# A change to a kernel

A Trainium2 kernel in raw Bass. Each change is traced through the code before it is run; then its result is given, and at the end why.

## The inputs

From the reference program:

~~~python
D_MODEL = 1024
BATCH = 1
SEQ = 1024
DEPTH = 1
D_MIX = 2 * D_MODEL
D_POOL = D_MIX // 2
D_MLSTM = D_MIX - D_POOL
POOL_WINDOWS = (2, 4, 8, 16)
N_POOL_GROUPS = len(POOL_WINDOWS)
POOL_GROUP_DIM = D_POOL // N_POOL_GROUPS
N_HEADS = 4
HEAD_DIM = D_MLSTM // N_HEADS
QKV_BLOCK = 4
N_QKV_BLOCKS = D_MLSTM // QKV_BLOCK
CONV_WIDTH = 5
CHUNK = 128
N_DIRS = 2
EPS = 1e-6
NEG_INF = -1e30
D_MIX_2 = D_MODEL
HEAD_DIM_2 = 64
W_A = D_MIX_2 // 4
W_B = D_MIX_2 // 4
W_C = D_MIX_2 - W_A - W_B
N_HEADS_A = W_A // HEAD_DIM_2
N_Q_HEADS = W_C // HEAD_DIM_2
GQA_GROUP = 4
N_KV_HEADS = N_Q_HEADS // GQA_GROUP
KV_W = N_KV_HEADS * HEAD_DIM_2
CONV_WIDTH_2 = 31
CONV_PAD = CONV_WIDTH_2 // 2
WINDOW = 128
BLOCK = 128
N_BUCKETS = 32
MAX_DISTANCE = 128
LN_EPS = 1e-5
NEG_INF_2 = -1e30
DEEPNORM_ALPHA = (2 * DEPTH) ** 0.25
DEEPNORM_BETA = (8 * DEPTH) ** -0.25
SPLITS = (W_A, W_A, W_A,
          W_B, W_B, W_B,
          W_C, KV_W, KV_W, W_C)
_drawn_inputs = setup_inputs
def setup_inputs(seed=0):
    out = dict(first_inputs(seed))
    for name, value in second_inputs(seed + 1).items():
        if name != "x":
            out[name + "_2"] = value
    return out
def setup_inputs(seed=0):
    import zlib
    import numpy as np
    out = dict(_drawn_inputs(seed))
    spreads = {}
    factors = {'conv_b': 3.953,
     'ln_in_b_2': 2.77,
     'gmlp_ln_g_2': 8.0,
     'gmlp_ln_b_2': 53.043,
     'b_spatial_2': 6.273,
     'conv_b_2': 8.0,
     'conv_ln_g_2': 8.0,
     'conv_ln_b_2': 39.963,
     'attn_sink_2': 64.0,
     'rel_bias_2': 5.475,
     'post_ln_b_2': 2.737}
    for name, (base, spread) in spreads.items():
        noise = np.random.default_rng([zlib.crc32(name.encode()), seed]).standard_normal(out[name].shape)
        drawn = base * np.exp(spread * noise) if base else spread * noise
        out[name] = __import__('jax').numpy.asarray(drawn.astype(out[name].dtype))
    for name, factor in factors.items():
        out[name] = (out[name] * factor).astype(out[name].dtype)
    return out
~~~

## The kernel

This version passes the check below. Parts that the changes do not touch are left out, as marked.

~~~python
from contextlib import ExitStack
import numpy as np
import concourse.bass as bass
from concourse import mybir
F32 = mybir.dt.float32
F32R = mybir.dt.float32r
ALU = mybir.AluOpType
ACT = mybir.ActivationFunctionType
AX_X = mybir.AxisListType.X
P = 128
S = 1024
D = 1024
NT = S // P
KT = D // P
HALF = 512
# ... lines 16 to 21 left out
XPAD = S + 2 * PAD
# ... lines 23 to 30 left out
GPAD = S + 2 * PAD2
HD2 = 64
ALPHA = 2.0 ** 0.25
RELS = 512
BAND = 3 * P
# ... lines 36 to 47 left out
def shape_constants():
# ... lines 49 to 54 left out
    for g, w in enumerate(WINDOWS):
        left = (w - 1) // 2
        right = w - 1 - left
        t = np.concatenate([np.arange(8), np.arange(S - 8, S)])
        count = np.minimum(t + right, S - 1) - np.maximum(t - left, 0) + 1
# ... lines 60 to 82 left out
def build(nc, I, out):
# ... lines 84 to 123 left out
    smz_d = nc.dram_tensor("smz", [P, KT, S], F32).ap()
# ... lines 125 to 130 left out
    with ctx:
        def sb(name, shape, dt=F32):
            return ctx.enter_context(nc.sbuf_tensor(name, shape, dt))
        def region(kb4, *groups):
            found = []
            for group in groups:
                with ExitStack() as tmp:
                    found += [tmp.enter_context(nc.sbuf_tensor(n, s, t)) for n, s, t in group]
            sb(f"pad_{groups[0][0][0]}", [P, kb4])
            return found
        def sem(name):
            return ctx.enter_context(nc.semaphore(name))
        wraw = sb("wraw", [P, KT, CW])
# ... lines 144 to 150 stand in the diff
             ("kt0", [P, NT, HD], F32), ("kt1", [P, NT, HD], F32),
             ("v0", [P, NT, AUG], F32), ("v1", [P, NT, AUG], F32),
             ("ST0", [P, NT, P], F32), ("ST1", [P, NT, P], F32), ("Wb", [P, 2, P], F32),
             ("yt1", [P, HALF], F32), ("tmpj", [P, 2, AUG], F32),
             ("smzb", [P, HALF], F32)],
# ... lines 156 to 168 stand in the diff
        cn = Q[:, 3, :].rearrange("p (t c) -> p t c", t=NT)
        gated = [Q[:, q, :].rearrange("p (m s) -> p m s", m=2) for q in range(3)]
        cacc = gated[2]
        def y2(j, part):
            if j < 4:
                return y2a[:, (j + 2) % 4, part, :]
            return (y2b, y2c)[j // 2 - 2][:, j % 2, part, :]
        (_k, vrow, vrow2, junk, relst, hot,
         px, pta, ptb, sz, yr, pw, pwhi, pwlo,
         hst,
         cva, mzs, _m, wgx, gx, gr, ga, wkx, kx, ak,
         hc0, Pm, kwb, bdh, Amat, hc1, Cst, tmpi, yt0, gs, nM, cols,
         rif, rl, rb, r4, rz, rp, rpc, rms8, rn,
         _y, gob, lgb, lbb, sqj,
         kA, kB, vt, qT2, rbias, sp, pT,
         _a, wsr, wsT, sg, bb, bsb,
         pog, pob) = region(
# ... lines 186 to 188 left out
            [("px", [P, 2, XPAD], F32), ("pta", [P, XPAD], F32), ("ptb", [P, XPAD], F32),
             ("sz", [P, 2, S], F32), ("yr", [P, 2, HALF], F32), ("pw", [P, 2, CW], F32),
             ("pwhi", [P, 2, CW], F32R), ("pwlo", [P, 2, CW], F32R)],
            [("hst", [P, NT, HALF], F32)],
            [("cva", [P, 2, S], F32), ("mzs", [P, 2, HALF], F32), ("_m", [P, KT, P], F32),
# ... lines 194 to 205 left out
            [("kA", [P, S], F32), ("kB", [P, S], F32), ("vt", [P, NT, P], F32), ("qT2", [P, 2, S], F32),
             ("rbias", [P, 4, BAND], F32), ("sp", [P, 2, 2, SPW], F32), ("pT", [P, 2, BAND], F32)],
            [("_a", [P, 5 * S], F32), ("wsr", [P, 4, P], F32), ("wsT", [P, 4, P], F32), ("sg", [P, 2, HALF], F32),
# ... lines 209 to 211 left out
        hcs, tmps = (hc0, hc1), (tmpi, tmpj)
        gsum = cva[:, 0, :]
        yts = (yt0, yt1)
# ... lines 215 to 240 left out
        bank = [ctx.enter_context(nc.psum_tensor(f"bank{i}", [P, 512], F32)) for i in range(4)]
        wide = [ctx.enter_context(nc.psum_tensor(f"wide{m}", [P, S], F32)) for m in range(2)]
        bank += [wide[i // 2][:, i % 2 * 512:(i % 2 + 1) * 512] for i in range(4)]
        names = (
# ... lines 245 to 249 left out
            "t_intra t_h t_x2 t_sp t_cv t_vt t_sc t_pt t_pv "
            "v_chain v_vec v_xn v_ulo v_px v_yr v_ylo v_hp v_ga v_glu v_conv v_gs v_r v_rif v_cols v_hw v_C "
            "v_tot v_h v_hn v_y1 v_h2 v_lnv v_nmr v_xh v_x2lo v_bnv v_ln2 v_ug v_sp v_yab v_cv2 v_s v_rc "
            "v_o v_cg v_pT v_y2lo v_r2 v_gain v_out "
            "a_rel a_ss a_sd a_uhi a_px a_mixhi a_sz a_yhi a_um a_c a_mz a_gsum a_r a_hq a_st a_W a_tmp a_t1 "
            "a_ymhi a_ss2 a_x2hi a_q a_av a_wsT a_glu a_k a_f a_cs "
            "a_p a_pT a_cg a_y2hi a_vt a_out "
# ... lines 257 to 269 left out
        GATE_MUL = {16 * h + m + 2: 4 * (h - 1) + i for h in range(1, NH) for m, i in TURN.items()}
        GATE_LOW = {16 * h + m + 3: 4 * (h - 1) + i for h in range(1, NH) for m, i in TURN.items()}
        def feature_tile(w, i):
            return (i % 2, i // 2) if w in (W_POOL, W_BA, W_BB, W_Q1) else (i // 2, i % 2)
        def head_quarter(n):
            return (2 * (n // 4) + n % 2, n % 4 // 2) if n >= 12 else (n // 2, n % 2)
        def yt_last(i):
            return hc0[:, 2 * i:2 * i + 2, :].rearrange("p a b -> p (a b)")
        def smz_last(i):
            return v0[:, :, :].rearrange("p a b -> p (a b)")[:, i * HALF:(i + 1) * HALF]
        def pair(x):
            g, n, p = x // 16, x % 16 // 2, x % 2
            lo = max(0, n - 1)
            return g, n, p, lo, min(NT, n + 2) - lo
# ... lines 284 to 290 stand in the diff
            if n < 8:
                j, hf = n // 2, n % 2
                return gated[1 if j < 2 else 2][:, j % 2, hf * HALF:(hf + 1) * HALF], j, hf
            g, hf, p, _ = piece(n - 8)
            return gated[g][:, p, hf * HALF:(hf + 1) * HALF], 4 + 2 * g + p, hf
        @block.sync
        def _(sp_):
            def wt(w):
                name, c, layout = plan[w]
                if w >= 1:
                    sp_.wait_ge(s["w_lo"], w)
                if layout == "o":
                    k = c // 2 * HALF
                    sp_.dma_start(wraw[:, :, :].rearrange("p (k b) n -> p k (b n)", b=2), sources[name][k:k + HALF, :].rearrange("(k p) n -> p k n", p=P)
# ... lines 305 to 412 left out
            def gate_rows(n):
                dst = smzb[:, :] if n < 12 else smz_last(n - 12)
# ... lines 415 to 417 left out
            def load_h2(t):
                sp_.dma_start(h2[:, t:t + 2, :], hpool_d[:, t:t + 2, :]).then_inc(s[f"l_h{t // 2}"], 16)
# ... lines 420 to 445 left out
            for t in range(NT):
# ... lines 447 to 449 left out
                sp_.dma_start(res_d[:, t, :], h2[:, t, :]).then_inc(s["o_sp0" if t < 3 else "o_sp1"], 16)
# ... lines 451 to 464 left out
            def biases(g, p):
                for i in (2 * p, 2 * p + 1):
                    band = bass.AP(rel_t, (4 * g + i) * P * RELS + P - 1, [[RELS - 1, P], [1, BAND]])
# ... lines 468 to 475 left out
            for p in range(2):
                sp_.wait_ge(s["v_s"], 30 + 2 * p)
# ... lines 478 to 500 left out
        def _(g_):
# ... lines 502 to 514 left out
            g_.memset(px[:, :, PAD + S:XPAD], 0.0).then_inc(s["g_init"], 1)
# ... lines 516 to 559 left out
            def gate_mul(n):
# ... lines 561 to 563 left out
                g_.tensor_tensor(y, y, smzb[:, :], ALU.mult).then_inc(s["g_ymul"], 1)
            def gate_low(n):
# ... lines 566 to 569 left out
                g_.tensor_tensor(ym_lo[:, j, sl], y, ym_hi[:, j, sl].bitcast(F32), ALU.subtract
                                 ).then_inc(s["g_ymlo"], 1)
            def units(h):
                g_.wait_ge(s["a_hq"], 12 * h + 8)
                g_.wait_ge(s["v_cols"], 1)
                for n in range(16 * h, 16 * h + 16):
# ... lines 576 to 581 left out
                    g_.tensor_tensor(Pm[:, n % 2, :], STs[h % 2][:, ck, :], Wb[:, n % 2, :], ALU.mult
# ... lines 583 to 605 left out
            def gain(t, half):
# ... lines 607 to 609 left out
                g_.tensor_tensor(h2[:, t, sl], h2[:, t, sl], gob[:, sl], ALU.mult).then_inc(s["g_gob"], 1)
# ... lines 611 to 619 left out
            g_.memset(glu[:, :, 0:PAD2], 0.0).then_inc(s["g_init"], 1)
            g_.memset(glu[:, :, PAD2 + S:GPAD], 0.0).then_inc(s["g_init"], 1)
# ... lines 622 to 638 left out
            def sinks(x):
                g, _, p, _, _ = pair(x)
                g_.tensor_copy(sp[:, x % 2, :, BAND], nsink[:, 4 * g + 2 * p:4 * g + 2 * p + 2]
                               ).then_inc(s["g_sk"], 1)
            def scale_p(x):
                g, _, _, _, nb = pair(x)
                g_.wait_ge(s["v_rc"], x + 1)
                for i in range(2):
                    row = sp[:, x % 2, i, BAND - nb * P:BAND]
# ... lines 648 to 671 left out
        def _(pe):
            last = {}
            def take(b, name, value):
                if b in last:
                    pe.wait_ge(s[last[b][0]], last[b][1])
                last[b] = (name, value)
                bank_of[name, value] = b
                return bank[b]
            ring, ring_n = [0, 0], [4]
            def ring_g(name, value):
                b = ring[0] % ring_n[0]
                ring[0] += 1
                return take(b, name, value)
            def ring_x(name, value):
                b = 4 + ring[1] % 4
                ring[1] += 1
                return take(b, name, value)
# ... lines 689 to 693 left out
            def group(w, i, hi, lo, name, value, ks=range(KT), ps=None, whole=True, part=0, parts=1):
# ... lines 695 to 705 left out
                for k in ks:
                    if k >= nk:
                        break
                    if layout == "f":
                        mt, nh = feature_tile(w, i)
                        c, t = slice(mt * P, (mt + 1) * P), slice(nh * HALF, (nh + 1) * HALF)
                        mm = three(ps[:, :], ((wh[:, k, c], wl[:, k, c]), (hi[:, k, t], lo[:, k, t])), k, KT)
                    elif layout == "o":
                        j, t = plan[w][1] // 2 * 4 + k, slice(i * P, (i + 1) * P)
                        mm = three(ps[:, :], ((hi(j)[:, t], lo(j)[:, t]), (wh[:, k, :], wl[:, k, :])),
                                   part * nk + k, parts * nk)
                    else:
                        c, t = slice(0, CW), slice(i * P, (i + 1) * P)
                        mm = three(ps[:, 0:CW],
                                   ((hi[:, k, t], lo[:, k, t]), (wh[:, k, c], wl[:, k, c])), k, KT)
# ... lines 721 to 725 left out
            ps = take(7, "v_vec", 1)
            pe.transpose(ps[:, 0:8], vrow[0:8, :], cst[0:8, C_ID:C_ID + 8]).then_inc(s["t_vec"], 1)
            for t in range(4):
                pe.wait_ge(s["v_xn"], t + 1)
                for j in range(KT - 1):
                    ps = bank[j] if t else take(j, "v_ulo", j + 1)
# ... lines 732 to 734 left out
            ps = take(7, "v_ulo", 8)
# ... lines 736 to 744 left out
            for k in range(KT):
# ... lines 746 to 750 left out
                group(0, 0, u_hi, u_lo, "a_px", 1, ks=range(k, k + 1), ps=ps, whole=False)
            group(0, 1, u_hi, u_lo, "a_px", 2)
# ... lines 753 to 756 left out
            for k in range(KT):
                pe.wait_ge(s["v_ulo"], KT + k + 1)
                group(0, 2, u_hi, u_lo, "a_px", 3, ks=range(k, k + 1), ps=ps)
                if k + 3 < KT:
                    turn_x(k + 3)
            for g in range(4):
                for i in range(0 if g else 3, 4):
                    group(2 * g, i, u_hi, u_lo, "a_px", 4 * g + i + 1)
# ... lines 765 to 773 left out
                for i in range(4):
                    group(2 * g + 1, i, u_hi, u_lo, "a_sz", 4 * g + i + 1)
# ... lines 776 to 784 left out
            pool_lo = lambda j: yp_lo[:, j, :]
# ... lines 786 to 793 left out
            for i in range(4):
                group(W_MX, i, u_hi, u_lo, "a_um", i + 1)
            for n in range(3):
                for i in range(4):
                    group(W_MX + n + 1, i, u_hi, u_lo, "a_um", 4 * n + 4 + i + 1)
            for i in range(4):
                group(W_MZ, i, u_hi, u_lo, "a_mz", i + 1)
# ... lines 801 to 803 left out
            for nh in range(2):
                ps = ring_x("a_gsum", nh + 1)
                for j in range(16):
                    q = 32 * (j % 4)
                    src = cc if j < KT else um
# ... lines 809 to 811 left out
            for i in range(4):
                group(W_MZ + 1, i, u_hi, u_lo, "a_mz", 4 + i + 1)
# ... lines 814 to 820 left out
            for i in range(4):
                group(W_MZ + 2, i, u_hi, u_lo, "a_mz", 8 + i + 1)
# ... lines 823 to 829 left out
            for i in range(4):
                group(W_MZ + 3, i, u_hi, u_lo, "a_mz", 12 + i + 1)
            turns, free = [0], [1, 5, 2, 6, 3, 7]
            def fill(name, value):
                turns[0] += 1
                return take(free[turns[0] % len(free)], name, value)
            def headwise(h, i):
                n, i = i // 4, i % 4
                if n == 0:
# ... lines 839 to 842 left out
                    mm = pe.matmul(ps[:, :], Amat[:, 2 * h + m, :], cc[:, 2 * h + m, nh * HALF:(nh + 1) * HALF],
                                   start=True, stop=True)
                else:
# ... lines 846 to 848 left out
                    for b in range(4):
                        t, m = 2 * i + b // 2, b % 2
                        tt = slice(t * P, (t + 1) * P)
                        if n == 1:
                            mm = pe.transpose(ps[:, b * P:(b + 1) * P], cc[:, 2 * h + m, tt], idn)
# ... lines 854 to 857 left out
            def scores(h, b):
                pe.wait_ge(s["a_hq"], 12 * h + 4)
                ps = fill("a_st", 2 * h + b + 1)
                for i in range(4):
                    t = slice((4 * b + i) * P, (4 * b + i + 1) * P)
                    for k in range(2):
                        mm = pe.matmul(ps[:, i * P:(i + 1) * P], cc[:, 2 * h + k, t], qTs[h % 2][:, k, t],
# ... lines 865 to 878 left out
            def units(h):
# ... lines 880 to 882 left out
                for n in range(16 * h, 16 * h + 16):
                    _, p, d, ck, r = unit(n)
                    if p:
                        i = upd_of(h, p - 1, d)
                        pe.wait_ge(s["v_C"], 2 * i + 2)
                        ps = take(0, "a_tmp", i + 1)
# ... lines 889 to 892 left out
                    if h + 1 < NH:
                        for i in FILL.get(n % 16, ()):
# ... lines 895 to 898 left out
                    ps = take(4 + n % 4, "v_h", n + 1)
                    pe.matmul(ps[:, 0:AUG], Pm[:, n % 2, :], v[:, ck, :], start=True, stop=True
                              ).then_inc(s["t_intra"], 1)
                    if p < NT - 1:
                        m = upd_of(h, p, d)
                        pe.wait_ge(s["g_kw"], m + 1)
                        for k in range(2):
                            ps = take(2 + k, "v_C", 2 * m + k + 1)
# ... lines 907 to 917 left out
            ps = take(6, "v_cols", 1)
# ... lines 919 to 926 left out
            m_lo = lambda j: ym_lo[:, j, :]
            pe.wait_ge(s["g_ymlo"], 8)
            for i, (c, t) in enumerate(out_order()[:8]):
                group(W_OM, t, m_hi, m_lo, "v_h2", i + 1)
                for q in {2: (0, 1), 3: (2, 3)}.get(i, ()):
# ... lines 932 to 935 left out
            def turn_x2(n):
# ... lines 937 to 939 left out
                for i in range(4):
                    mm = pe.transpose(ps[:, i * P:(i + 1) * P], h2[:, 4 * hf + i, j * P:(j + 1) * P], idn)
                mm.then_inc(s["t_x2"], 1)
            begun = {}
            for i, (c, t) in enumerate(PAIR):
# ... lines 945 to 948 left out
                for n in {12: (0, 1, 2, 3), 14: (4, 5), 15: (6, 7)}.get(i, ()):
                    turn_x2(n)
            ps = ring_g("a_glu", 1)
            for k in range(KT):
                pe.wait_ge(s["v_x2lo"], k + 1)
                group(W_BA, 0, x2_hi, x2_lo, "a_glu", 1, ks=range(k, k + 1), ps=ps)
            for w, i in X2_GROUPS[1:4]:
                n = x2_count(W_2 + w, i)
                group(W_2 + w, i, x2_hi, x2_lo, "a_glu", n)
# ... lines 958 to 960 left out
            for k in range(KT):
                pe.wait_ge(s["v_x2lo"], KT + k + 1)
                group(W_BA, 2, x2_hi, x2_lo, "a_glu", 5, ks=range(k, k + 1), ps=ps)
                if k + 11 < 16:
                    turn_x2(k + 11)
            for w, i in X2_GROUPS[5:]:
                n = x2_count(W_2 + w, i)
                group(W_2 + w, i, x2_hi, x2_lo, "a_glu", n)
# ... lines 969 to 971 left out
            for i in range(NT):
                group(W_AV, i, x2_hi, x2_lo, "a_av", i + 1)
            pe.wait_ge(s["l_rows2"], 80)
            ps = take(3, "a_wsT", 1)
# ... lines 976 to 978 left out
            for i in range(4):
                group(W_KV, i, x2_hi, x2_lo, "a_k" if i < 2 else "a_vt", i % 2 + 1)
            for i in range(4):
                group(W_Q0, i, x2_hi, x2_lo, "a_q", i + 1)
                if i < 2:
                    pe.wait_ge(s["a_vt"], 2)
                    ps = take(3, "a_vt", 3 + i)
# ... lines 986 to 989 left out
                if i == 2:
                    pe.wait_ge(s["a_wsT"], 1)
                    ps = take(3, "v_sp", 2)
# ... lines 993 to 996 left out
            for i in range(4):
                group(W_AU, i, x2_hi, x2_lo, "a_f", i + 1)
            for i in range(4):
                group(W_AG, i, x2_hi, x2_lo, "a_f", 4 + i + 1)
            pe.wait_ge(s["v_ln2"], NT)
            for n in range(4):
                m, hf = n // 2, n % 2
                ps = take(4 + n, "v_sp", n + 3)
# ... lines 1005 to 1011 left out
            for i in range(4):
                group(W_CG0, i, x2_hi, x2_lo, "a_f", 8 + i + 1)
                if i == 1:
                    pe.wait_ge(s["v_cv2"], 2 * TAPS2)
                    for b in range(4):
                        ps = take(4 + b, "v_ln2", NT + 2 * b + 2)
                        for k in range(4):
                            t, m = 2 * b + k // 2, k % 2
                            mm = pe.transpose(ps[:, k * P:(k + 1) * P], cacc[:, m, t * P:(t + 1) * P], idn)
                        mm.then_inc(s["t_cv"], 1)
            def pair_scores(x):
                g, n, p, lo, nb = pair(x)
                if x in (0, 1, 16, 17, 24, 25):
                    pe.wait_ge(s["a_q"], {0: 4, 1: 4, 16: 5, 17: 6, 24: 7, 25: 8}[x])
# ... lines 1026 to 1032 stand in the diff
                _, _, _, _, nb = pair(x)
                for i in range(2):
                    pe.wait_ge(s["g_nm"], 2 * x + i + 1)
                    ps = take(4 + i, ("a_pT", "v_pT")[i], x + 1)
                    for b in range(nb):
                        mm = pe.transpose(ps[:, b * P:(b + 1) * P],
                                          sp[:, x % 2, i, BAND - (nb - b) * P:BAND - (nb - b - 1) * P], idn)
# ... lines 1040 to 1052 stand in the diff
                if n < 4:
                    w, i, name, value, hi, lo = W_CG1, n, "v_cg", n + 1, x2_hi, x2_lo
                elif n < 8:
                    w, i, name, value, hi, lo = W_Q1, n - 4, "a_q", n + 1, x2_hi, x2_lo
                else:
                    w, i, name, value, hi, lo = W_O2 + (n - 8) // NT, n % NT, "v_r2", n - 7, y2_hi, y2_lo
                if ks[0] == 0:
                    side_bank[n] = take(b, name, value)
                group(w, i, hi, lo, name, value, ks=ks, ps=side_bank[n])
            side_bank = {}
            y2_hi = lambda j: y2(j, 0)
            y2_lo = lambda j: y2(j, 1)
            pe.wait_ge(s["l_kB"], 32)
            pe.wait_ge(s["a_vt"], 4)
            for i in range(2):
                group(W_BG, i, x2_hi, x2_lo, "a_f", 13 + i, ps=take(2 + i, "a_f", 13 + i))
            pe.wait_ge(s["v_ln2"], 2 * NT)
            for n in range(4):
                m, hf = n // 2, n % 2
                ps = take(4 + n, "a_cs", n + 1)
                for k in range(4):
                    mm = pe.transpose(ps[:, k * P:(k + 1) * P], cn[:, 4 * hf + k, m * P:(m + 1) * P], idn)
                mm.then_inc(s["t_cv"], 1)
            for i in range(2, 4):
                group(W_BG, i, x2_hi, x2_lo, "a_f", 13 + i, ps=take(i, "a_f", 13 + i))
            pair_scores(0)
# ... lines 1079 to 1097 stand in the diff
                    pe.wait_ge(s["v_y2lo"], 14)
                if t >= 4:
                    pe.wait_ge(s["v_y2lo"], 16)
# ... lines 1101 to 1108 stand in the diff
        @block.vector
        def _(ve):
            count = [0]
            def mark(ins):
                count[0] += 1
                ins.then_inc(s["v_chain"], 1)
            def chain(ins):
                count[0] += 1
                ins.then_inc(s["v_chain"], 1)
                ve.wait_ge(s["v_chain"], count[0])
            def scale_x(t):
                ve.wait_ge(s["a_sd"], t + 2)
                chain(ve.reciprocal(rs[:, t:t + 1], sd[:, t:t + 1]))
                ve.tensor_scalar(xr[:, t, :], xr[:, t, :], rs[:, t:t + 1], None, ALU.mult
                                 ).then_inc(s["v_xn"], 1)
            def low_u(n):
# ... lines 1125 to 1128 left out
                ve.scalar_tensor_tensor(u_lo[:, j, sl], ps[:, :], VT[:, V_G + j:V_G + j + 1],
                                        u_hi[:, j, sl].bitcast(F32), ALU.mult, ALU.subtract
# ... lines 1131 to 1148 left out
            for g in range(4):
                w = WINDOWS[g]
                left = (w - 1) // 2
                for m in range(2):
# ... lines 1153 to 1160 left out
                    tot = src[:, PAD - left:PAD - left + S]
                    e = C_EDGE + 16 * g
                    chain(ve.tensor_tensor(tot[:, 0:8], tot[:, 0:8], cst[:, e:e + 8], ALU.mult))
                    chain(ve.tensor_tensor(tot[:, S - 8:S], tot[:, S - 8:S], cst[:, e + 8:e + 16], ALU.mult))
                    ve.scalar_tensor_tensor(px[:, m, PAD:PAD + S], tot, 1.0 / w, px[:, m, PAD:PAD + S],
# ... lines 1166 to 1170 left out
                for m in range(2):
                    ve.wait_ge(s["a_mixhi"], 3 * g + m + 2)
                    ve.tensor_tensor(pxlo[:, m, :], px[:, m, PAD:PAD + S], pxhi[:, m, :].bitcast(F32), ALU.subtract
                                     ).then_inc(s["v_px"], 1)
                ve.wait_ge(s["a_sz"], 4 * g + 4)
                for i in range(5):
# ... lines 1177 to 1184 left out
                    if i:
# ... lines 1186 to 1189 left out
                        ve.tensor_tensor(yp_lo[:, 2 * g + dt, sl], yr[:, n % 2, :],
# ... lines 1191 to 1236 left out
            for j in range(KT):
# ... lines 1238 to 1244 left out
                for q in (0, 1, 3, 4):
                    sh = q - mid
                    a0, a1 = max(0, -sh), S - max(0, sh)
# ... lines 1248 to 1321 left out
            def mix_y(h, i):
# ... lines 1323 to 1336 left out
                ve.scalar_tensor_tensor(y, cc[:, jt, nh * HALF:(nh + 1) * HALF], VT[:, V_SK + jt:V_SK + jt + 1], y,
# ... lines 1338 to 1428 left out
            def sum_h(c, t):
# ... lines 1430 to 1434 left out
                r = h2[:, t, c // 2 * HALF:(c // 2 + 1) * HALF]
# ... lines 1436 to 1445 left out
            def half_stats(t, half):
                return ve.bn_stats(bn[:, t, half, :], h2[:, t, half * HALF:(half + 1) * HALF])
            def tile_stats(t):
# ... lines 1449 to 1453 left out
                else:
                    chain(ve.tensor_tensor(h2[:, t, HALF:D], h2[:, t, HALF:D], gob[:, HALF:D], ALU.mult))
# ... lines 1456 to 1458 left out
            def tile_centre(t):
                chain(ve.scalar_tensor_tensor(h2[:, t, :], h2[:, t, :], mv[:, t, 0:1], lgb[:, :],
                                              ALU.subtract, ALU.mult))
            def tile_scale(t):
                ve.wait_ge(s["a_sd"], 1 + NT + NH + t + 1)
                chain(ve.reciprocal(rs[:, t:t + 1], sd[:, t:t + 1]))
                ve.scalar_tensor_tensor(h2[:, t, :], h2[:, t, :], rs[:, t:t + 1], lbb[:, :],
                                        ALU.mult, ALU.add).then_inc(s["v_xh"], 1)
            def low_x2(n):
# ... lines 1468 to 1471 left out
                ve.tensor_tensor(x2_lo[:, j, sl], ps[:, :], x2_hi[:, j, sl].bitcast(F32), ALU.subtract
# ... lines 1473 to 1512 left out
            for n in range(4):
                m, nh = feature_tile(W_BB, n)
                ve.wait_ge(s["a_glu"], x2_count(W_BB, n))
                gsl = glu[:, m, PAD2 + nh * HALF:PAD2 + (nh + 1) * HALF]
# ... lines 1517 to 1519 left out
            def conv2(q0, q1):
                for q in range(q0, q1):
                    for m in range(2):
                        src, acc = glu[:, m, q:q + S], wide[m][:, :]
# ... lines 1524 to 1538 left out
            def low_y2(n):
                src, j, hf = y_tile(n)
                sl = slice(hf * HALF, (hf + 1) * HALF)
                ve.wait_ge(s["a_y2hi"], n + 1)
                ve.tensor_tensor(y2(j, 1)[:, sl], src, y2(j, 0)[:, sl].bitcast(F32), ALU.subtract
                                 ).then_inc(s["v_y2lo"], 1)
# ... lines 1545 to 1559 left out
            for n in range(4):
                m, sl = n // 2, slice(n % 2 * HALF, (n % 2 + 1) * HALF)
                ve.wait_ge(s["a_f"], 4 + n + 1)
                ve.tensor_tensor(gated[1][:, m, sl], gated[1][:, m, sl], agb[:, m, sl], ALU.mult
# ... lines 1564 to 1581 left out
            for n in range(4):
                low_y2(n)
# ... lines 1584 to 1593 left out
            def pair_scores(x):
                g, n, p, _, nb = pair(x)
                off = P if n == 0 else 0
                if n == 0:
                    ve.wait_ge(s[f"l_rb{p}"], 32 * (g + 1))
                for i in range(2):
                    ps = filled(ve, "t_sc", 2 * x + i + 1, "v_s", 2 * x + i + 1)
                    if x >= 2:
                        ve.wait_ge(s["t_pt"], 2 * x + i - 3)
                    h = 4 * g + 2 * p + i
                    ve.tensor_tensor_reduce(sp[:, x % 2, i, BAND - nb * P:BAND], ps[:, 0:nb * P],
                                            rbias[:, 2 * p + i, off:off + nb * P], 1.0, nsink[:, h:h + 1],
                                            ALU.add, ALU.min, nm[:, x % 2, i:i + 1]).then_inc(s["v_s"], 1)
            def row_scale(x):
                ve.wait_ge(s["a_p"], 2 * x + 2)
                ve.reciprocal(rcx[:, x % 2, :], smx[:, x % 2, :]).then_inc(s["v_rc"], 1)
            def gate_out(x):
                g, n, p, _, _ = pair(x)
                if x == 0:
                    ve.wait_ge(s["a_f"], 12)
                if x == 16:
                    ve.wait_ge(s["v_cg"], 4)
                ps = filled(ve, "t_pv", x + 1, "v_o", x + 1)
                y = gated[g][:, p, n * P:(n + 1) * P]
                ve.tensor_tensor(y, ps[:, 0:P], y, ALU.mult).then_inc(s["v_o"], 1)
# ... lines 1619 to 1627 stand in the diff
                    ps = filled(ve, "t_gemm", first[W_CG1] + n + 1, "v_cg", n + 1)
                    y = gated[1][:, m, nh * HALF:(nh + 1) * HALF]
                    ve.wait_ge(s["a_cg"], n + 1)
                    ve.scalar_tensor_tensor(y, y, 1.0, ps[:, :], ALU.add, ALU.mult).then_inc(s["v_cg"], 1)
                elif n >= 8:
                    c, t = (n - 8) // NT, n % NT
                    ps = filled(ve, "t_gemm", first[W_O2] + n - 7, "v_r2", n - 7)
                    ve.wait_ge(l_x[t], 32)
                    r = res[:, t, c * HALF:(c + 1) * HALF]
                    ve.scalar_tensor_tensor(r, r, ALPHA, ps[:, :], ALU.mult, ALU.add).then_inc(s["v_r2"], 1)
            ve.wait_ge(s["g_sk"], 1)
            pair_scores(0)
            for n in range(4, 8):
                src, j, hf = y_tile(n)
                ve.wait_ge(s["a_cs"], n - 3)
                ve.wait_ge(s["a_f"], 12 + n - 3)
                ve.tensor_tensor(src, src, gated[1][:, j - 2, hf * HALF:(hf + 1) * HALF], ALU.mult
                                 ).then_inc(s["v_yab"], 1)
            pair_scores(1)
            row_scale(0)
# ... lines 1648 to 1666 stand in the diff
                ve.wait_ge(s["v_bnv"], stats[0])
                chain(ve.bn_aggr(mv[:, t, :], bn[:, t, :, :].rearrange("p b s -> p (b s)")))
                ve.tensor_scalar(v1_[:, t:t + 1], mv[:, t, 1:2], LN_EPS, None, ALU.add).then_inc(s["v_lnv"], 1)
                mark(ve.scalar_tensor_tensor(res[:, t, :], res[:, t, :], mv[:, t, 0:1], pog[:, :],
                                             ALU.subtract, ALU.mult))
                ve.wait_ge(s["v_chain"], count[0])
                ve.wait_ge(s["a_sd"], 1 + 2 * NT + NH + 2 + t + 1)
                ins = ve.reciprocal(rs[:, t:t + 1], sd[:, t:t + 1])
                if t < LATE_2:
                    ins.then_inc(s["v_gain"], 1)
                    return
                chain(ins)
                ve.scalar_tensor_tensor(res[:, t, :], res[:, t, :], rs[:, t:t + 1], pob[:, :],
# ... lines 1680 to 1692 left out
        def _(ac):
# ... lines 1694 to 1708 left out
            def high_u(n):
                hf, j = n // 8, n % 8
                ps = filled(ac, "t_x", n + 1, "v_ulo", n + 1)
                ac.activation(u_hi[:, j, hf * HALF:(hf + 1) * HALF], ps[:, :], ACT.Copy,
                              scale=VT[:, V_G + j:V_G + j + 1]).then_inc(s["a_uhi"], 1)
            def pooled(g, i):
                m, nh = feature_tile(2 * g, i)
                ps = filled(ac, "t_gemm", first[2 * g] + i + 1, "a_px", 4 * g + i + 1)
                ac.activation(px[:, m, PAD + nh * HALF:PAD + (nh + 1) * HALF], ps[:, :], ACT.Copy
# ... lines 1718 to 1723 left out
            ac.activation(whi[0][:, :, :], wraw[:, :, :], ACT.Copy).then_inc(s["w_hi"], 1)
# ... lines 1725 to 1734 left out
            for g in range(4):
# ... lines 1736 to 1739 left out
                if g == 0:
                    ps = filled(ac, "t_vec", 3, "a_rel", 1)
                    ac.activation(relst[:, :], ps[0:8, :], ACT.Copy).then_inc(s["a_rel"], 1)
# ... lines 1743 to 1746 left out
                ac.activation(pwhi[:, :, :], pw[:, :, :], ACT.Copy).then_inc(s["a_mixhi"], 1)
                for i in range(4):
# ... lines 1749 to 1751 left out
                    if i < 2:
                        ac.wait_ge(s["v_px"], 5 * g + i + 1)
                        ac.activation(pxhi[:, i, :], px[:, i, PAD:PAD + S], ACT.Copy).then_inc(s["a_mixhi"], 1)
                if g == 3:
                    ac.wait_ge(s["t_mix"], 16)
                for i in range(4):
                    n = 4 * g + i
                    ac.wait_ge(s["v_yr"], n + 1)
                    ac.activation(yp_hi[:, 2 * g + i // 2, (i % 2) * HALF:(i % 2 + 1) * HALF], yr[:, n % 2, :],
                                  ACT.Copy).then_inc(s["a_yhi"], 1)
            def conv_silu(j):
                ac.wait_ge(s["v_conv"], j + 1)
                ac.activation(cc[:, j, :], cva[:, j % 2, :], ACT.Silu).then_inc(s["a_c"], 1)
            for h in range(NH):
                for i in range(4):
                    m, nh = i // 2, i % 2
                    ps = filled(ac, "t_gemm", first[W_MX + h] + i + 1, "a_um", 4 * h + i + 1)
                    ac.activation(um[:, 2 * h + m, nh * HALF:(nh + 1) * HALF], ps[:, :], ACT.Copy
# ... lines 1770 to 1775 left out
            for n in range(16):
# ... lines 1777 to 1783 left out
                if n == 3:
                    for nh in range(2):
                        ps = filled(ac, "t_gsum", nh + 1, "a_gsum", nh + 1)
                        ac.activation(gsum[:, nh * HALF:(nh + 1) * HALF], ps[:, :], ACT.Copy).then_inc(s["a_gsum"], 1)
# ... lines 1788 to 1792 left out
            def evac_features(h, i):
# ... lines 1794 to 1801 left out
                if i < 4:
                    m, nh = i // 2, i % 2
                    ac.activation(qTs[h % 2][:, m, nh * HALF:(nh + 1) * HALF], ps[:, :], ACT.Copy
                                  ).then_inc(s["a_hq"], 1)
                elif i < 8:
                    ac.activation(kts[h % 2][:, t:t + 2, :], pv, ACT.Copy).then_inc(s["a_hq"], 1)
                else:
                    ac.activation(vs[h % 2][:, t:t + 2, 0:HD], pv, ACT.Copy).then_inc(s["a_hq"], 1)
            def evac_scores(h, b):
# ... lines 1811 to 1813 left out
                ac.activation(STs[h % 2][:, 4 * b:4 * b + 4, :], ps[:, :].rearrange("p (c t) -> p c t", c=4), ACT.Copy
# ... lines 1815 to 1824 left out
            def weight(n):
# ... lines 1826 to 1830 left out
                ac.activation(Wb[:, n % 2, :], brd(q)[:, d, :], ACT.Exp, bias=cols[:, 3, r:r + 1]
                              ).then_inc(s["a_W"], 1)
            def turned_h(n):
# ... lines 1834 to 1837 left out
                ac.activation(yts[n % 2][:, :], ps[:, :], ACT.Copy, scale=VT[:, j:j + 1]).then_inc(s["a_t1"], 1)
            def skip_part(n):
# ... lines 1840 to 1842 left out
                ac.activation(yt_last(n - 12), cc[:, j, nh * HALF:(nh + 1) * HALF], ACT.Copy,
                              scale=VT[:, V_SK + j:V_SK + j + 1]).then_inc(s["a_t1"], 1)
            def high_y(n):
# ... lines 1846 to 1852 left out
                ac.activation(ym_hi[:, j, nh * HALF:(nh + 1) * HALF], y, ACT.Copy).then_inc(s["a_ymhi"], 1)
# ... lines 1854 to 1858 left out
            def units(h):
                weight(16 * h)
                for n in range(16 * h, 16 * h + 16):
# ... lines 1862 to 1867 left out
                    if p:
# ... lines 1869 to 1872 left out
                        ac.activation(tmps[p % 2][:, d, :], ps[:, 0:AUG], ACT.Copy, scale=cols[:, 0, r:r + 1]
                                      ).then_inc(s["a_tmp"], 1)
                    if h + 1 < NH:
                        for i in FILL.get(m, ()):
# ... lines 1877 to 1910 left out
            def square_h(t, half=1):
# ... lines 1912 to 1916 left out
                ac.activation(sqj[:, 0:HALF], h2[:, t, half * HALF:(half + 1) * HALF], ACT.Square,
# ... lines 1918 to 1921 left out
            def high_x2(*ns):
                for n in ns:
                    hf, j = n // 8, n % 8
                    ps = filled(ac, "t_x2", n + 1, "v_x2lo", n + 1)
                    ac.activation(x2_hi[:, j, hf * HALF:(hf + 1) * HALF], ps[:, :], ACT.Copy
                                  ).then_inc(s["a_x2hi"], 1)
            def glu_part(w, i):
# ... lines 1929 to 1931 left out
                if w == W_BA:
                    ac.activation(glu[:, m, PAD2 + nh * HALF:PAD2 + (nh + 1) * HALF], ps[:, :], ACT.Copy
# ... lines 1934 to 1940 left out
            def high_w(w):
                ac.wait_ge(s["l_wraw"], 16 * (w + 1))
                ac.wait_ge(s["t_gemm"], done(w - 2))
                ac.activation(whi[w % 2][:, :, :], wraw[:, :, :], ACT.Copy).then_inc(s["w_hi"], 1)
# ... lines 1945 to 1971 left out
            for n in range(4):
                ps = filled(ac, "t_gemm", first[W_KV] + n + 1, "a_k" if n < 2 else "a_vt", n % 2 + 1)
                sl = slice((n % 2) * HALF, (n % 2 + 1) * HALF)
                if n < 2:
                    ac.activation(kA[:, sl], ps[:, :], ACT.Copy).then_inc(s["a_k"], 1)
                else:
                    ac.activation(qT2[:, 0, sl], ps[:, :], ACT.Copy).then_inc(s["a_vt"], 1)
# ... lines 1979 to 1983 left out
            ac.activation(wsT[:, :, :], ps[:, :].rearrange("p (h i) -> p h i", h=4), ACT.Copy).then_inc(s["a_wsT"], 1)
            for b in range(2):
                ps = filled(ac, "t_vt", b + 2, "a_vt", 3 + b)
                ac.activation(vt[:, 4 * b:4 * b + 4, :], ps[:, :].rearrange("p (t c) -> p t c", t=4), ACT.Copy
                              ).then_inc(s["a_vt"], 1)
            def queries(w, i, value):
                m, nh = feature_tile(w, i)
                ps = filled(ac, "t_gemm", first[w] + i + 1, "a_q", value)
                ac.activation(qT2[:, m, nh * HALF:(nh + 1) * HALF], ps[:, :], ACT.Copy, scale=-HD2 ** -0.5
# ... lines 1993 to 1997 left out
            def high_y2(n):
                src, j, hf = y_tile(n)
                if n < 8:
                    ac.wait_ge(s["v_yab"], n + 1)
                else:
                    ac.wait_ge(s["v_o"], piece(n - 8)[3] + 1)
                ac.activation(y2(j, 0)[:, hf * HALF:(hf + 1) * HALF], src, ACT.Copy).then_inc(s["a_y2hi"], 1)
# ... lines 2005 to 2009 left out
            for i in range(4):
                features(W_AG, i, agb, 4, ACT.Silu)
# ... lines 2012 to 2014 left out
            for n in range(4):
                high_y2(n)
# ... lines 2017 to 2026 left out
                ac.activation(gated[2][:, m, hf * HALF:(hf + 1) * HALF], ps[:, :], ACT.Silu,
                              scale=VT[:, V_LG + m:V_LG + m + 1], bias=VT[:, V_LB + m:V_LB + m + 1]
                              ).then_inc(s["a_cs"], 1)
            for i in range(2, 4):
                features(W_BG, i, gated[1], 12, ACT.Silu)
            def weights(x):
                nb = pair(x)[4]
                ac.wait_ge(s["g_sk"], x + 2)
                for i in range(2):
                    ac.wait_ge(s["v_s"], 2 * x + i + 1)
                    row = sp[:, x % 2, i, BAND - nb * P:BAND + 1]
                    ac.activation(row, row, ACT.Exp, scale=-1.0, bias=nm[:, x % 2, i:i + 1],
                                  accum_out=smx[:, x % 2, i:i + 1]).then_inc(s["a_p"], 1)
# ... lines 2040 to 2048 stand in the diff
                    ps = filled(ac, "t_gemm", first[W_CG1] + n + 1, "v_cg", n + 1)
                    ac.activation(gated[1][:, m, nh * HALF:(nh + 1) * HALF], ps[:, :], ACT.Tanh, scale=0.5
                                  ).then_inc(s["a_cg"], 1)
                elif n < 8:
                    ac.wait_ge(s["t_sc"], 16 if n < 6 else 32)
                    queries(W_Q1, n - 4, n + 1)
            weights(0)
            for n in range(4, 8):
                high_y2(n)
            side_out(0)
            weights(1)
# ... lines 2060 to 2071 stand in the diff
                if t < LATE_2:
                    ac.wait_ge(s["v_gain"], t + 1)
                    ac.activation(res[:, t, :], res[:, t, :], ACT.Copy, scale=rs[:, t:t + 1]).then_inc(s["a_out"], 1)
_INS = ['x', 'norm_in_g', 'w_in', 'pool_w', 'pool_scale', 'conv_w', 'conv_b', 'w_q', 'w_k', 'w_v', 'w_gates',
        'b_gates', 'mh_norm_w', 'skip_w', 'w_out', 'norm_out_g', 'ln_in_g_2', 'ln_in_b_2', 'w_in_2',
        'gmlp_ln_g_2', 'gmlp_ln_b_2', 'w_spatial_2', 'b_spatial_2', 'conv_w_2', 'conv_b_2', 'conv_ln_g_2',
        'conv_ln_b_2', 'attn_sink_2', 'rel_bias_2', 'w_out_2', 'post_ln_g_2', 'post_ln_b_2']
def kernel(**inputs):
    import numpy as _np
    import concourse.bacc as _bacc
    from concourse import mybir as _mybir
    from concourse.bass_utils import run_bass_kernel_spmd as _run
    nc = _bacc.Bacc("TRN2", target_bir_lowering=False, num_devices=1)
# ... lines 2085 to 2090 left out
    out = nc.dram_tensor("out_0", (1, S, D), F32, kind="ExternalOutput").ap()
# ... lines 2092 to 2094 left out
~~~

## The check

Each version is built for the chip and then run in the instruction-level simulator with its race detector on. The run must end, and the outputs must be finite and agree with the reference within bounds. A version can fail by a data race, a semaphore race, a deadlock, NaN or inf, wrong values, a read of memory that it has not written, or a refusal by the build. The simulator fills memory that was never written with NaN and refuses most reads of bytes that still belong to an earlier tile.

## Change 1, to the kernel above

~~~diff
--- before.py
+++ after.py
@@ -144,7 +144,7 @@
         whi = [sb(f"whi{i}", [P, KT, CW], F32R) for i in range(2)]
         wlo = [sb(f"wlo{i}", [P, KT, CW], F32R) for i in range(2)]
         SL = KT * S
-        (u_hi, u_lo, qT0, qT1, kt0, kt1, v0, v1, ST0, ST1, Wb, yt1, tmpj, smzb, h2, Q, y2a, _q, y2b, glu, _h, agb) = region(
+        (u_hi, u_lo, qT0, qT1, kt0, kt1, v0, v1, ST0, ST1, Wb, yt1, tmpj, smzb, h2, Q, y2a, _q, y2b, glu, _h, agb, _b, pTb) = region(
             2 * SL,
             [("u_hi", [P, KT, S], F32R), ("u_lo", [P, KT, S], F32R)],
             [("qT0", [P, 2, S], F32), ("qT1", [P, 2, S], F32),
@@ -156,13 +156,15 @@
             [("h2", [P, NT, D], F32), ("Q", [P, 4, NT * CW], F32)],
             [("y2a", [P, 4, 2, S], F32R), ("_q", [P, 2, NT * CW], F32), ("y2b", [P, 2, 2, S], F32R)],
             [("glu", [P, 2, GPAD], F32), ("_h", [P, 6 * S - 2 * GPAD - 4], F32), ("agb", [P, 2, S], F32)],
+            [("_b", [P, 2 * SL - 2 * S], F32), ("pTb", [P, 2, S], F32)],
         )
         xr, yp_hi, um, ym_hi, x2_hi, res = region(
             SL, [("xr", [P, NT, D], F32)], [("yp_hi", [P, KT, S], F32R)], [("um", [P, KT, S], F32)],
             [("ym_hi", [P, KT, S], F32R)], [("x2_hi", [P, KT, S], F32R)], [("res", [P, NT, D], F32)])
-        yp_lo, cc, ym_lo, x2_lo, y2c = region(
+        yp_lo, cc, ym_lo, x2_lo, y2c, _c, pTc = region(
             SL, [("yp_lo", [P, KT, S], F32R)], [("cc", [P, KT, S], F32)],
-            [("ym_lo", [P, KT, S], F32R)], [("x2_lo", [P, KT, S], F32R)], [("y2c", [P, 2, 2, S], F32R)])
+            [("ym_lo", [P, KT, S], F32R)], [("x2_lo", [P, KT, S], F32R)], [("y2c", [P, 2, 2, S], F32R)],
+            [("_c", [P, 2 * S], F32), ("pTc", [P, 2, S], F32)])
         qTs, kts, vs, STs = (qT0, qT1), (kt0, kt1), (v0, v1), (ST0, ST1)
         pxhi, pxlo = yp_hi[:, 6:8, :], yp_lo[:, 6:8, :]
         xn = Q[:, 0, :].rearrange("p (t c) -> p t c", t=NT)
@@ -284,7 +286,11 @@
         def piece(i):
             g, hf, p = i // 4, i % 4 // 2, i % 2
             return g, hf, p, 16 * g + 8 * hf + 6 + p
-        PIECE = {piece(i)[3] + 1: i for i in range(8)}
+        PIECES = {piece(i)[3] + 2: (i, i + 1) for i in range(0, 8, 2)}
+        def pT_of(x, i):
+            if x % 2 == 0:
+                return pT[:, i, :]
+            return (pTb if x < 16 else pTc)[:, i, HALF:HALF + BAND]
         SIDE_OUT = {0: 1, 3: 2, 6: 3, 8: 4, 11: 5, 14: 6, 16: 7}
         SIDE_OUT.update({17 + t: 8 + t for t in range(2 * NT)})
         def y_tile(n):
@@ -1026,7 +1032,7 @@
                 for i in range(2):
                     ko = 64 * i
                     keys = kA if i == g else kB
-                    ps = take(i, "v_s", 2 * x + i + 1)
+                    ps = take(6 * (x % 2) + i, "v_s", 2 * x + i + 1)
                     pe.matmul(ps[:, 0:nb * P], qT2[ko:ko + 64, p, n * P:(n + 1) * P],
                               keys[ko:ko + 64, lo * P:(lo + nb) * P], start=True, stop=True).then_inc(s["t_sc"], 1)
             def turn_p(x):
@@ -1040,13 +1046,13 @@
                     mm.then_inc(s["t_pt"], 1)
             def weigh(x):
                 g, _, _, lo, nb = pair(x)
-                ps = take(6 + x % 2, "v_o", x + 1)
+                ps = take(4 + x % 2, "v_o", x + 1)
                 pe.wait_ge(s["a_pT"], x + 1)
                 pe.wait_ge(s["v_pT"], x + 1)
                 for b in range(nb):
                     for i in range(2):
                         mm = pe.matmul(ps[64 * i:64 * i + 64, 0:P], vt[:, lo + b, g * HD2:(g + 1) * HD2],
-                                       pT[:, i, b * P:(b + 1) * P], start=(b == 0), stop=(b == nb - 1))
+                                       pT_of(x, i)[:, b * P:(b + 1) * P], start=(b == 0), stop=(b == nb - 1))
                 mm.then_inc(s["t_pv"], 1)
             def side(n, ks=range(KT)):
                 b = 2 + n % 2
@@ -1079,19 +1085,24 @@
             side(0)
             pair_scores(1)
             side(1)
-            for x in range(32):
-                if x:
-                    weigh(x - 1)
-                if x == 16:
+            for x0 in range(0, 32, 2):
+                if x0:
+                    weigh(x0 - 2)
+                    weigh(x0 - 1)
+                if x0 + 2 < 32:
+                    pair_scores(x0 + 2)
+                    pair_scores(x0 + 3)
+                if x0 == 16:
                     pe.wait_ge(s["v_y2lo"], 8)
-                turn_p(x)
-                if x + 2 < 32:
-                    pair_scores(x + 2)
-                if x < 16:
-                    for k in range(3 * x, 3 * x + 3):
-                        side(2 + k // KT, range(k % KT, k % KT + 1))
-                else:
-                    side(8 + x - 16)
+                for x in (x0, x0 + 1):
+                    turn_p(x)
+                    if x < 16:
+                        for k in range(3 * x, 3 * x + 3):
+                            side(2 + k // KT, range(k % KT, k % KT + 1))
+                    else:
+                        side(8 + x - 16)
+            weigh(30)
+            weigh(31)
             def tail(i):
                 c, t = TAIL[i]
                 if i == 0:
@@ -1101,8 +1112,6 @@
                 group(W_O2 + 2 + c, t, y2_hi, y2_lo, "v_r2", 17 + i, ps=take(i % 4, "v_r2", 17 + i))
             for i in range(len(TAIL)):
                 tail(i)
-                if i == 0:
-                    weigh(31)
         def filled(eng, t_name, t_value, name, value):
             eng.wait_ge(s[t_name], t_value)
             return bank[bank_of[name, value]]
@@ -1619,9 +1628,9 @@
             def turned(x):
                 nb = pair(x)[4]
                 ps = filled(ve, "t_pt", 2 * x + 2, "v_pT", x + 1)
-                if x:
-                    ve.wait_ge(s["t_pv"], x)
-                ve.tensor_copy(pT[:, 1, 0:nb * P], ps[:, 0:nb * P]).then_inc(s["v_pT"], 1)
+                if x >= 2:
+                    ve.wait_ge(s["t_pv"], x - 1)
+                ve.tensor_copy(pT_of(x, 1)[:, 0:nb * P], ps[:, 0:nb * P]).then_inc(s["v_pT"], 1)
             def side_out(n):
                 if n < 4:
                     m, nh = feature_tile(W_CG1, n)
@@ -1648,19 +1657,26 @@
             side_out(0)
             for n in range(4, 8):
                 low_y2(n)
-            for x in range(33):
-                if x + 1 < 32:
-                    row_scale(x + 1)
-                if x:
-                    gate_out(x - 1)
-                if x < 32:
-                    turned(x)
-                if x + 2 < 32:
-                    pair_scores(x + 2)
-                if x in SIDE_OUT:
-                    side_out(SIDE_OUT[x])
-                if x in PIECE:
-                    low_y2(8 + PIECE[x])
+            for x0 in range(0, 34, 2):
+                if x0:
+                    gate_out(x0 - 2)
+                    gate_out(x0 - 1)
+                if x0 < 32:
+                    row_scale(x0 + 1)
+                    turned(x0)
+                if x0 + 2 < 32:
+                    pair_scores(x0 + 2)
+                if x0 in SIDE_OUT:
+                    side_out(SIDE_OUT[x0])
+                for i in PIECES.get(x0, ()):
+                    low_y2(8 + i)
+                if x0 < 32:
+                    turned(x0 + 1)
+                if x0 + 2 < 32:
+                    row_scale(x0 + 2)
+                    pair_scores(x0 + 3)
+                if x0 + 1 in SIDE_OUT:
+                    side_out(SIDE_OUT[x0 + 1])
             def final_norm(t):
                 ve.bn_stats(bn[:, t, 1, :], res[:, t, HALF:D]).then_inc(s["v_bnv"], 1)
                 stats[0] += 1
@@ -2040,9 +2056,9 @@
             def turned(x):
                 nb = pair(x)[4]
                 ps = filled(ac, "t_pt", 2 * x + 1, "a_pT", x + 1)
-                if x:
-                    ac.wait_ge(s["t_pv"], x)
-                ac.activation(pT[:, 0, 0:nb * P], ps[:, 0:nb * P], ACT.Copy).then_inc(s["a_pT"], 1)
+                if x >= 2:
+                    ac.wait_ge(s["t_pv"], x - 1)
+                ac.activation(pT_of(x, 0)[:, 0:nb * P], ps[:, 0:nb * P], ACT.Copy).then_inc(s["a_pT"], 1)
             def side_out(n):
                 if n < 4:
                     m, nh = feature_tile(W_CG1, n)
@@ -2060,12 +2076,12 @@
             for x in range(33):
                 if x < 32:
                     turned(x)
+                for i in PIECES.get(x, ()):
+                    high_y2(8 + i)
                 if x in SIDE_OUT:
                     side_out(SIDE_OUT[x])
                 if x + 2 < 32:
                     weights(x + 2)
-                if x in PIECE:
-                    high_y2(8 + PIECE[x])
             for t in range(NT):
                 ac.wait_ge(s["v_lnv"], NH + NT + 2 + t + 1)
                 root(sd[:, t:t + 1], v1_[:, t:t + 1])
~~~

### Trace

1. The hunks, in order.
 - Region 1 (2*SL = 16384 floats) gains `_b` (14336) and `pTb` (2048). Region 3 (SL = 8192) gains `_c` (2048) and `pTc` (2048). Both unpack lists grow in the same order.
 - `PIECE` becomes `PIECES`, and `pT_of` picks `pT`, `pTb` or `pTc`.
 - PE scores move to banks `6 * (x % 2) + i`, and `weigh` moves to bank `4 + x % 2`.
 - The PE loop runs in pairs, and `weigh(30)` and `weigh(31)` come before the tails.
 - DVE `turned` waits `t_pv >= x - 1`, and the DVE loop runs in pairs.
 - ACT `turned` changes in the same way, and `high_y2` moves ahead of `side_out`.

2. Aliases of `pTb`. `pTb` starts at 14336. With CW = 256 (`cn` has NT*CW = 2048), Q starts at 8192, so `Q[:, 3]`, which is `cn`, covers 14336..16383. `y2b` starts at 8192 + 4096 = 12288, so its row 1 is 14336..15359 (part 0) and 15360..16383 (part 1). The slice `HALF:HALF + BAND` gives 14848..15231 for i=0 and 15872..16255 for i=1. That is y2 tile j=5, second half, columns 512..895.

3. Does `pTb` overwrite `cn` too early? The last printed reads of `cn` are the transposes that increment `t_cv`, placed on PE before `pair_scores(0)`. The first write is `turned(1)`, after `t_pt` 3 (ACT) or 4 (DVE), which later PE transposes increment. The Trainium skill's TensorE page says matmuls complete in program order, so the reads are over. Closed.

4. Does y2 overwrite live `pTb`? j=5 first half is piece 1 at x=8, columns 0..511, disjoint from 512..895. Second half is piece 3: `piece(3)` = (0, 1, 1, 15), so `high_y2(11)` waits `v_o >= 16`. `gate_out(15)` waits `t_pv` 16, which is `weigh(15)`, the last reader of `pTb`. `low_y2(11)` waits `a_y2hi` 12 behind that. Closed.

5. `pTc` sits at 2048..4095. `y2c` row 1 covers the same bytes, so the slices used are j=7, columns 512..895, and also part of `x2_lo` tiles 2 and 3. The last reader of `x2_lo` is `side(7)`: steps k=40..47, where x=13 gives 39..41 and x=15 gives 45..47. `turned(17)` waits `t_pt` 35/36, incremented by PE transposes issued afterwards. j=7 first half (piece 5, x=24) is disjoint. Second half (piece 7) waits `v_o >= 32`, after `weigh(31)`. Closed.

6. Rotation of the P buffers. `turned(x)` overwrites the buffer of x-2 and waits `t_pv >= x - 1`, meaning `weigh(x-2)` finished. At x=2 the wait is 1. At x=17 the buffer is fresh. At x=31 the wait is 30, which is `weigh(29)`, reader of the old `pTc`. `weigh` reads `nb * P` columns, exactly those that both `turned` functions write. It waits `a_pT` and `v_pT` at x+1.

7. PSUM before the loop. Scores 0 use banks 0,1. Scores 1 use banks 6,7, whose last records are `a_cs` 3 and 4; ACT makes those before `weights(0)`. T0 takes banks 4,5 after `a_cs` 1,2.
 In the loop at x0=2, `weigh(0)` takes bank 4 after `a_pT` 2 and `weigh(1)` takes bank 5 after `v_pT` 2. Scores 4 and 5 take 0,1 and 6,7 after `v_s` 5..8. T2 takes 4,5 after `v_o` 1 and 2. T3 takes 4,5 after `a_pT` 3 and `v_pT` 3. Sides stay in 2,3. Each reuse waits on its own evacuation, so ACT and DVE never meet in bank 4. No collision.

8. Could the first trips lock? PE: S2 (`v_s` 1,2), S3 (`v_s` 3,4), T0 (`g_nm` 1,2), side steps, T1. DVE before the loop has done scores 0 and 1 and `row_scale(0)`. It then does `row_scale(1)` (`a_p` 4, from ACT `weights(1)`, before ACT's loop), `turned(0)`, scores 2 (`t_pt` 1,2, T0), `side_out(1)`, `turned(1)`, `row_scale(2)` (`a_p` 6), scores 3 (`t_pt` 3,4). `a_p` 6 comes from `weights(2)` at ACT x=0, which needs `turned(0)` and `v_s` 6; DVE has already issued both things it depends on. Next trip, `gate_out(0)` and `gate_out(1)` need `weigh(0)` and `weigh(1)`, which need only the `turned` results. No cycle.

9. Middle trip, x0=16. PE: weigh 14, 15, S18 and S19 (`v_s` 33..36), `v_y2lo` 8 from before the loop, T16 (`v_o` 15,16), `side(8)`, T17, `side(9)`. DVE: gates 14 and 15, `row_scale(17)`, `turned(16)`, scores 18, `low_y2(10)` and `low_y2(11)`. These wait `a_y2hi` 11,12, made by ACT after `turned(16)` and `v_o` 16. Neither waits on later DVE work. `side(9)` takes bank 3 after `a_q` 8, which ACT makes at x=16. DVE `side_out(8)` at the end of the trip needs `side(8)`, issued before T17. Closed.

10. Do the sides keep up? `side(3)` starts at x=2 and waits `v_cg` 2 (trip 0). `side(4)` starts at x=5 and waits `v_cg` 3 (`SIDE_OUT[3]`, end of trip 2). `side(5)` starts at x=8 and waits `v_cg` 4 (trip 6). `side(10)` at x=18 waits `v_r2` 1 (end of trip 16). `side(11)` at x=19 waits `v_r2` 2 from position 18, before `turned(19)`. S16 and S17 at x0=14 wait `a_q` 5,6, made at ACT x=8 and 11. S24 and S25 at x0=22 wait 7,8, made at 14 and 16. ACT's `t_sc` 32 at x=14 needs S15, issued at x0=12. All are available earlier.

11. Two-deep `sp`, `nm`, `smx`, `rcx`. Scores x wait `t_pt` 2x+i-3, so T(x-2) has read that `sp` row; behind it stand `g_nm`, `v_rc` and `a_p` of x-2. `row_scale(x0+2)` follows `turned(x0+1)`, whose `t_pt` implies `scale_p(x0)` finished reading `rcx`. `row_scale(x0+1)` likewise follows the previous trip's `turned(x0-1)`. The order of `v_rc` increments is unchanged. The inner GpSimd waits are left out; the printed `scale_p` waits only `v_rc`.

12. Bias reload: sync waits `v_s` 30 and 32, the last uses by x=14 and x=15, done in DVE trip 12. Scores 16 and 17 come in trip 14. No lock.

13. End. At x0=30 no scores are issued, and T30 and T31 run with sides 22 and 23. `weigh(30)` waits `a_pT` 32 and `weigh(31)` waits `v_pT` 32. DVE trip 32 does both gates, `side_out(23)`, `low_y2(14)` and `low_y2(15)`; ACT x=32 feeds them after `v_o` 32. The tails wait `v_y2lo` 14 and 16, both reachable, and banks 0..3 wait on finished evacuations. `SIDE_OUT` keys through 32 are all visited, and each piece appears once.

14. Legality: `pTb` and `pTc` are F32 SBUF operands on partitions 0..127, like `pT`, for ACT, DVE and PE. The added groups total 16384 and 4096 floats, within their pads, so SBUF does not grow.

15. Weighing. No fault follows from the printed lines. The riskiest new access is `pTb` lying under y2 tile 5; it is closed by `ac.wait_ge(s["v_o"], piece(n - 8)[3] + 1)` together with the `HALF` offset. The remaining risk is in left-out lines, mainly the GpSimd loop. The forecast is a pass.

Verdict before the run: it passes the check (chance of passing: 90 in 100).

### Result

The version passed the check. It also gave the right result on a Trainium2 chip.

## Why change 1 passed

A near version failed with a data race:

~~~text
PsumBankConflict: PSUM bank conflict (core 0): Activation READ(wide0) and the earlier PE WRITE(wide0) both use PSUM bank 4, partitions 0-31, and nothing orders them: the earlier instruction is PE instruction #4264 and engine Activation is only synchronized with PE instructions through #4250.
Prior Instruction I-6574 :  PE Matmult out=[dt.float32@wide0_set+384:[[1024, 64], [1, 128]]] in=[dt.float32@pT_set+128:[[768, 128], [1, 128]], dt.float32@vt_set+128:[[1024, 128], [1, 64]]] start_tensor_calc=False stop_tensor_calc=True tile_size=(128, 64) tile_position=(0, 0) 
[cut]
~~~

From that version to this one:

~~~diff
--- before.py
+++ after.py
@@ -1047,12 +1047,10 @@
             def weigh(x):
                 g, _, _, lo, nb = pair(x)
-                if x >= 2:
-                    pe.wait_ge(s["v_o"], x - 1)
-                ps = bank[4 + x % 2]
+                ps = take(4 + x % 2, "v_o", x + 1)
                 pe.wait_ge(s["a_pT"], x + 1)
                 pe.wait_ge(s["v_pT"], x + 1)
                 for b in range(nb):
                     for i in range(2):
-                        mm = pe.matmul(ps[64 * i:64 * i + 64, BAND:BAND + P], vt[:, lo + b, g * HD2:(g + 1) * HD2],
+                        mm = pe.matmul(ps[64 * i:64 * i + 64, 0:P], vt[:, lo + b, g * HD2:(g + 1) * HD2],
                                        pT_of(x, i)[:, b * P:(b + 1) * P], start=(b == 0), stop=(b == nb - 1))
                 mm.then_inc(s["t_pv"], 1)
@@ -1625,7 +1623,7 @@
                 if x == 16:
                     ve.wait_ge(s["v_cg"], 4)
-                ve.wait_ge(s["t_pv"], x + 1)
+                ps = filled(ve, "t_pv", x + 1, "v_o", x + 1)
                 y = gated[g][:, p, n * P:(n + 1) * P]
-                ve.tensor_tensor(y, bank[4 + x % 2][:, BAND:BAND + P], y, ALU.mult).then_inc(s["v_o"], 1)
+                ve.tensor_tensor(y, ps[:, 0:P], y, ALU.mult).then_inc(s["v_o"], 1)
             def turned(x):
                 nb = pair(x)[4]
~~~

The tightest place is bank 4. `turn_p` puts head 0 of every pair there, and `weigh(x)` with even x now writes it too. PE issues T(x0), T(x0+1), then `weigh(x0)`, so bank 4 holds T(x0+1) until ACT's `turned(x0+1)` has read it. `ps = take(4 + x % 2, "v_o", x + 1)` waits on the bank's last record, `a_pT` x0+2, and leaves `v_o` x0+1 for the next transpose.

The near version wrote through `ps = bank[4 + x % 2]`. For `weigh(0)` its waits were only `a_pT` 1 and `v_pT` 1, while ACT could still be reading T1 in bank 4. The message matches: a PE matmul from `pT` (even x) into `wide0_set+384`, against an Activation READ of bank 4. ACT's read is likely `turned` of the following odd x; the message names only the PE instruction. Columns 384 and up are disjoint from the transposes but lie in the same bank and quadrants. The PSUM page of the Trainium skill says a different address in the same bank × quadrant still collides; the message applies the same rule.

By the code, the near version also left T(x0+2) unordered with `gate_out`'s read of bank 4, since `last` kept `a_pT` (not run as a separate case). With `take`, T(x0+2) waits `v_o`.

The trace in hindsight. The forecast was right. Step 7 decided it: `weigh(0)` takes bank 4 after `a_pT` 2, and T2 takes it after `v_o` 1. Both recount correctly.

Step 8 is false in its reason: "DVE has already issued both things it depends on". Only `v_s` 6 comes from DVE; the `turned(0)` ahead of `weights(2)` is ACT's own and waits `t_pt` 1 from PE. ACT's `side_out(1)` also precedes it. There is still no cycle.

Step 15 ranked the `pTb` alias as the riskiest access; the near run puts the failure in bank 4, which step 7 had closed. Step 11 left the GpSimd waits open in left-out lines; the pass settles that doubt, and the aliasing and lock doubts, for this version.

To carry over. When a change lets a matmul share a PSUM bank with another use, check that its wait covers the latest pending reader of the whole bank and quadrant, disjoint columns included, and that the next writer waits for this matmul's own reader.
